# A change to a kernel

A Trainium2 kernel in raw Bass. Each change is traced through the code before it is run; then its result is given, and at the end why.

## The inputs

From the reference program:

~~~python
D_MODEL = 2048
BATCH = 1
SEQ = 256
DEPTH = 1
PLE_DIM = 256
D_FF = 5632
EPS = 1e-6
MLA_HEADS = 8
QK_NOPE = 128
QK_ROPE = 64
QK_HEAD = QK_NOPE + QK_ROPE
V_HEAD = 128
Q_LORA = 512
KV_LORA = 256
ROPE_BASE = 10000.0
Q_BLOCK = 128
MLA_OUT = MLA_HEADS * V_HEAD
MLA_IN = Q_LORA + KV_LORA + QK_ROPE
RWKV_HEAD = 64
RWKV_HEADS = 16
RWKV_DIM = RWKV_HEADS * RWKV_HEAD
DECAY_LORA = 64
AAA_LORA = 64
GATE_LORA = 128
GN_EPS = 64e-5
RWKV_IN = 3 * RWKV_DIM + DECAY_LORA + AAA_LORA + GATE_LORA
D_MIX = MLA_OUT + RWKV_DIM
D_IN = MLA_IN + RWKV_IN
kernel_name = "hymba_mla_rwkv7_macaron_ple"
~~~

The reference program's inputs, by name, type and shape:

~~~text
x: float32 [1, 256, 2048]
p: float32 [1, 1, 256, 256]
norm_ffn1: float32 [1, 2048]
w1_gate: float32 [1, 2048, 5632]
w1_up: float32 [1, 2048, 5632]
w1_down: float32 [1, 5632, 2048]
norm_mix: float32 [1, 2048]
w_in: float32 [1, 2048, 4160]
q_a_norm: float32 [1, 512]
w_q_b: float32 [1, 512, 1536]
kv_a_norm: float32 [1, 256]
w_kv_b: float32 [1, 256, 2048]
q_norm: float32 [1, 192]
k_norm: float32 [1, 192]
mu_shift: float32 [1, 3328]
w0: float32 [1, 1024]
w_w2: float32 [1, 64, 1024]
a0: float32 [1, 1024]
w_a2: float32 [1, 64, 1024]
w_g2: float32 [1, 128, 1024]
k_k: float32 [1, 1024]
k_a: float32 [1, 1024]
r_k: float32 [1, 16, 64]
ln_x_w: float32 [1, 1024]
ln_x_b: float32 [1, 1024]
w_out: float32 [1, 2048, 2048]
norm_ffn2: float32 [1, 2048]
w2_gate: float32 [1, 2048, 5632]
w2_up: float32 [1, 2048, 5632]
w2_down: float32 [1, 5632, 2048]
norm_ple: float32 [1, 2048]
w_ple_gate: float32 [1, 2048, 2048]
w_ple_proj: float32 [1, 256, 2048]
~~~

## The kernel

This version passes the check below. Parts that the changes do not touch are left out, as marked.

~~~python
from contextlib import ExitStack
import numpy as np
import concourse.bass as bass
from concourse import mybir
F32 = mybir.dt.float32
F32R = mybir.dt.float32r
U32 = mybir.dt.uint32
ALU = mybir.AluOpType
ACT = mybir.ActivationFunctionType
X_AXIS = mybir.AxisListType.X
P = 128
SEQ, D, FF, PLE = 256, 2048, 5632, 256
TT = SEQ // P
# ... lines 14 to 17 left out
Q_LORA, KV_LORA = 512, 256
MLA_IN = Q_LORA + KV_LORA + ROPE
RH, RN = 16, 64
# ... lines 21 to 24 left out
EPS, GN_EPS = 1e-6, 64e-5
CHUNK = 64
NCHUNK = SEQ // CHUNK
# ... lines 28 to 41 left out
PROJ = FFN2 + FFN_BLOCKS
GATE = PROJ + 2
BLOCKS = GATE + 16
def block_width(n):
    if WIN <= n < QB:
# ... lines 47 to 53 stand in the diff
    rate = -np.exp(-0.5)
    parts = {
        "ident": s == t,
        "cum_in": rate * (same & (s <= t)),
        "cum_ex": rate * (same & (s < t)),
        "cum_all": rate * ((s // CHUNK) == np.arange(2)[None, :]),
        "mask_b": np.concatenate([-1.0 * (same & (s < t)), same & (s <= t)], 1),
        "mask_k": np.concatenate([same & (s < t), same & (s <= t)], 1),
        "mask_bt": -1.0 * (same & (s > t)),
        "two_heads": (s // RN) == (t // RN),
# ... lines 64 to 80 left out
def hybrid_layer(nc, table, w, out, DEBUG=None):
    where = constant_table()[1]
    ctx = ExitStack()
    with ctx:
# ... lines 85 to 104 left out
        HT = base[0]
# ... lines 106 to 114 left out
        def const(name):
            a, n = where[name]
            return con[:, a:a + n]
# ... lines 118 to 160 left out
        alpha = sb("alpha", [P, TT, 256])
        B_ = sb("B_", [P, TT, 256])
        Kd = sb("Kd", [P, TT, 256])
        R_ = sb("R_", [P, TT, 256])
        vv = sb("vv", [P, TT, 256])
        gg = sb("gg", [P, TT, 256])
        bonus = sb("bonus", [P, TT, 256])
        lnc = sb("lnc", [P, 2, 256])
# ... lines 169 to 171 left out
        X = sb("X", [P, 8, P], at=HT)
        Q = sb("Q", [P, 8, P], at=HT + 4096)
        XT = sb("XT", [P, 8, P])
        AB = sb("AB", [P, 8, 256])
        AK = sb("AK", [P, 8, 256])
        FT = sb("FT", [P, 8, P])
        PCM = sb("PCM", [P, NCHUNK, 2, P])
# ... lines 179 to 181 left out
        U = sb("U", [P, TT, 256])
        S = sb("S", [P, 2, P])
        oo = sb("oo", [P, TT, 256])
        tmp = sb("tmp", [P, TT, 256])
        hsg = sb("hsg", [P, 2, 8])
        wl3 = sb("wl3", [P, 3, 256])
        hsf = sb("hsf", [P, 2, 8])
        pc = sb("pc", [P, 2, NCHUNK])
        base[0] = WHI0
        zz = sb("zz", [P, TT, 3, 256])
        pv3 = sb("pv3", [P, TT, 3, 256])
        gc = sb("gc", [P, 6, 256])
        aa = sb("aa", [P, TT, 256])
        sigw = sb("sigw", [P, TT, 256])
        ggn = sb("ggn", [P, TT, 256])
# ... lines 197 to 203 left out
        bon = sb("bon", [P, TT, 256])
        assert base[0] <= WHI0 + 4 * BLK * (WHI + WLO)
        z_dram = nc.dram_tensor("z_scratch", [SEQ + 1, RWKV_IN], F32, kind="Internal").ap()
        PS = ctx.enter_context(nc.psum_tensor("PS", [P, 8, COLS], F32))
        ident = const("ident")
        def sem(name):
            return ctx.enter_context(nc.semaphore(name))
        ident_loaded, gains_loaded, x_loaded, con_loaded = map(sem, ("ident_loaded", "gains_loaded", "x_loaded", "con_loaded"))
        raw_loaded = [sem(f"raw_loaded{k}") for k in range(RAW)]
        hi_ready, lo_ready, block_used = map(sem, ("hi_ready", "lo_ready", "block_used"))
        gains_turned, banks_read = sem("gains_turned"), sem("banks_read")
        xT_turned, xT_hi_ready, xT_ready = map(sem, ("xT_turned", "xT_hi_ready", "xT_ready"))
        squares, var_ready, rstd_ready = sem("squares"), sem("var_ready"), sem("rstd_ready")
# ... lines 217 to 223 stand in the diff
        lora_mixed, lora_curved, lora_turned, lora_ready = map(sem, ("lora_mixed", "lora_curved", "lora_turned", "lora_ready"))
        lat_squares, lat_turned, lat_hi, lat_ready = map(sem, ("lat_squares", "lat_turned", "lat_hi", "lat_ready"))
        q_evac, kv_evac, q_squares, q_summed, k_squares = map(sem, ("q_evac", "kv_evac", "q_squares", "q_summed", "k_squares"))
        qkn_ready, v4_ready, qk_turned, qT_ready, kT_ready = map(sem, ("qkn_ready", "v4_ready", "qk_turned", "qT_ready", "kT_ready"))
        scored, neg_max, exps, probs_ready, probs_turned = map(sem, ("scored", "neg_max", "exps", "probs_ready", "probs_turned"))
        PT_a, PT_v, attended, head_hi, heads_out = map(sem, ("PT_a", "PT_v", "attended", "head_hi", "heads_out"))
# ... lines 230 to 236 stand in the diff
        y_done, y_ready, w1_done, w1_ready, w2_done, w2_ready = map(
            sem, ("y_done", "y_ready", "w1_done", "w1_ready", "w2_done", "w2_ready"))
        ws_done, u_ready, rs_copied, ds_done, s_ready, ou_done, ou_read = map(
            sem, ("ws_done", "u_ready", "rs_copied", "ds_done", "s_ready", "ou_done", "ou_read"))
        o_ready, o_turned = sem("o_ready"), sem("o_turned")
        proj_evac, p_loaded, p_turned, p_hi, p_ready, gate_ready, y_added, stored = map(
            sem, ("proj_evac", "p_loaded", "p_turned", "p_hi", "p_ready", "gate_ready", "y_added", "stored"))
# ... lines 244 to 247 left out
        def load_block(sp, n, src, it=0):
            kt, c = src.shape[1], src.shape[2]
            if n >= RAW:
                sp.wait_ge(lo_ready, n - RAW + 1 + 12 * it)
            sp.dma_start(raw[:, n % RAW, 0:kt * c].rearrange("p (k c) -> p k c", k=kt), src).then_inc(
                raw_loaded[n % RAW], 16)
        def split_hi(act, n, it=0):
# ... lines 255 to 261 left out
        def split_lo(dve, n, it=0):
# ... lines 263 to 270 left out
        def products(pe, n, hi, lo, kts, banks, cols, first, last, it=0):
            pe.wait_ge(lo_ready, n + 1 + 12 * it)
            wd = cols * len(banks)
            for j, kt in enumerate(kts):
                for t in range(TT):
                    for g in range(len(banks)):
                        acc = PS[:, banks[g][t], 0:cols]
# ... lines 278 to 315 left out
        def h_turn(pe, f, i, it=0):
# ... lines 317 to 323 left out
        def down(pe, f, n, i, it=0):
# ... lines 325 to 346 left out
        def silu(act, f, B, it=0):
# ... lines 348 to 351 left out
        def hT_part_hi(act, f, i, it=0):
# ... lines 353 to 370 left out
        def hidden(dve, f, n, i, it=0):
# ... lines 372 to 377 left out
        def hT_part_lo(dve, f, i, it=0):
# ... lines 379 to 382 left out
        def update_x(dve, n, j, factor, it=0):
# ... lines 384 to 445 left out
        def z_out(act, ci):
# ... lines 447 to 450 left out
            for t in range(TT):
                dst = zl[:, t, :] if ci == 0 else zm[:, t, 0:cols] if ci == 1 else zm[:, t, Q_LORA:MLA_IN] if ci == 2 \
# ... lines 453 to 455 left out
        def act_w_in(act):
            act.wait_ge(rstd_ready, 2)
            for s in range(4 * NCH):
# ... lines 459 to 472 left out
                if s == 25:
                    act.wait_ge(lat_turned, 1)
                    for kt in range(6):
                        dst = hT_hi[:, kt, :] if kt < 4 else kvT_hi[:, kt - 4, :]
# ... lines 477 to 512 left out
        def link(dve, ins, per=0, it=0):
# ... lines 514 to 583 left out
        def pe_mla(pe):
            with pe.Fori(0, HEADS // 4) as it:
# ... lines 586 to 601 left out
                for hh in range(4):
                    acc = PS[:, 2 + hh // 2, (hh % 2) * SEQ:(hh % 2 + 1) * SEQ]
# ... lines 604 to 606 left out
                for k in range(3):
                    pe.wait_ge(probs_ready, 2 * it + (1 if k == 0 else 2))
                    for hh in range(4):
                        src = sc0[:, hh, :] if k == 0 else sc1[:, hh, (k - 1) * P:k * P]
# ... lines 611 to 642 left out
        def dve_mla(dve):
            first, per = links[0], MLA_LINKS
            q4 = q[:, :, :].rearrange("p t (h d) -> p t h d", h=HEADS)
            kv4 = kv[:, :, :].rearrange("p t (h d) -> p t h d", h=HEADS)
            with dve.Fori(0, HEADS // 4) as it:
                def chain(ins):
                    link(dve, ins, per, it)
# ... lines 650 to 659 left out
                for i, (sc, n) in enumerate(((sc0, P), (sc1, SEQ))):
                    dve.wait_ge(scored, 2 * it + i + 1)
                    src = PS[:, 0, :].rearrange("p (h k) -> p h k", h=4) if i == 0 else \
# ... lines 663 to 680 left out
        GROUPS = RH // 4
        def pool_aux(pool):
            pool.wait_ge(con_loaded, 16)
            nc.gpsimd.memset(zeros[:, :], 0.0).then_inc(zero_row, 1)
            pool.wait_ge(zero_row, 1)
# ... lines 686 to 695 left out
            pool.dma_start(mul[:, :], w["mu_shift"][3 * RD:].unsqueeze(0).broadcast_to([P, LORA])).then_inc(lora_loaded, 16)
            pool.dma_start(gqk[:, 0, :], w["q_norm"].unsqueeze(0).broadcast_to([P, QK])).then_inc(gqk_loaded, 16)
            pool.dma_start(gqk[:, 1, :], w["k_norm"].unsqueeze(0).broadcast_to([P, QK])).then_inc(gqk_loaded, 16)
# ... lines 699 to 702 left out
                pool.wait_ge(z_evac, ci + 1)
                c = (ci - 3) * COLS
                pool.dma_start(z_dram[1:SEQ + 1, c:c + COLS].rearrange("(t p) c -> p t c", p=P), zst[:, ci % 2, :, :]).then_inc(
                    z_stored[ci % 2], 16)
# ... lines 707 to 723 stand in the diff
                c = bass.ds(256 * r + k * RD, 256)
                sp.dma_start(zz[:, :, k, :], z_dram[1:SEQ + 1, c].rearrange("(t p) c -> p t c", p=P)).then_inc(group_loaded, 16)
                sp.dma_start(pv3[:, :, k, :], z_dram[0:SEQ, c].rearrange("(t p) c -> p t c", p=P)).then_inc(group_loaded, 16)
                sp.dma_start(gc[:, k, :], w["mu_shift"][c].unsqueeze(0).broadcast_to([P, 256])).then_inc(group_loaded, 16)
            for k, name in enumerate(("k_k", "k_a", "r_k")):
                v = w[name] if name != "r_k" else w[name].rearrange("h n -> (h n)")
                sp.dma_start(gc[:, 3 + k, :], v[cols].unsqueeze(0).broadcast_to([P, 256])).then_inc(group_loaded, 16)
            for k, (m, b) in enumerate((("w_w2", "w0"), ("w_a2", "a0"))):
                sp.dma_start(wl3[0:64, k, :], w[m][:, cols]).then_inc(group_loaded, 16)
                sp.dma_start(wl3[64:65, k, :], w[b][cols].unsqueeze(0)).then_inc(group_loaded, 16)
            sp.dma_start(wl3[:, 2, :], w["w_g2"][:, cols]).then_inc(group_loaded, 16)
        def norm_loads(sp, r):
            for k, name in enumerate(("ln_x_w", "ln_x_b")):
                sp.dma_start(lnc[:, k, :], w[name][bass.ds(256 * r, 256)].unsqueeze(0).broadcast_to([P, 256])).then_inc(norm_loaded, 16)
        def sp_rwkv(sp):
            sp.wait_ge(z_stored[0], 48)
            sp.wait_ge(z_stored[1], 48)
            sp.wait_ge(heads_out, 2)
# ... lines 742 to 754 stand in the diff
            return a.rearrange("p s (b two l) -> p s b two l", two=2, l=l)[:, :, :, 0, :]
        HALF_BANKS = ((6, 4, 5), (7, 2, 3))
        def pe_gates(pe, r, part):
            if part == 0:
                pe.wait_ge(heads_out, 1 + r) if not isinstance(r, int) or r else pe.wait_ge(heads_out, 2)
                pe.wait_ge(group_loaded, LOADS * r + LOADS)
                for k in range(2):
                    for t in range(TT):
                        ins = nc.tensor.matmul(PS[:, k, t * 256:(t + 1) * 256], lora_t[0:65, k, t * P:(t + 1) * P],
                                               wl3[0:65, k, :], start=True, stop=True)
            elif part == 1:
                pe.wait_ge(gates_ready, 2 * r + 2)
                for t in range(TT):
                    nc.tensor.matmul(PS[:, 0, t * 256:(t + 1) * 256], lora_t[:, 2, t * P:(t + 1) * P], wl3[:, 2, :],
                                     start=True, stop=True)
                    ins = nc.tensor.matmul(PS[:, 1, t * 256:(t + 1) * 256], const("cum_in"), sigw[:, t, :], start=True, stop=True)
            else:
                pe.wait_ge(exps_ready, 5 * r + 3)
                for t in range(TT):
                    nc.tensor.matmul(PS[:, 0, t * 256:(t + 1) * 256], const("cum_ex"), sigw[:, t, :], start=True, stop=True)
                    for pr in range(2):
                        ins = nc.tensor.matmul(PS[:, 1, pr * 4 + 2 * t:pr * 4 + 2 * t + 2], sigw[:, t, pr * P:(pr + 1) * P],
                                               const("cum_all"), start=True, stop=True)
            ins.then_inc(lora_out, 1)
        def systems(lo=0, hi=8):
            return [(s, s // 4, (s // 2) % 2, s % 2) for s in range(lo, hi)]
        def pe_scores(pe, r):
            for k, src in enumerate((alpha, B_, Kd, R_)):
# ... lines 783 to 785 left out
                for pr in range(2):
                    for t in range(TT):
                        ins = nc.tensor.transpose(PS[:, k, (2 * pr + t) * P:(2 * pr + t + 1) * P],
                                                  src[:, t, pr * P:(pr + 1) * P], ident)
                ins.then_inc(turned, 1)
            pe.wait_ge(AR_a, 3 * r + 3)
            pe.wait_ge(AR_v, 3 * r + 3)
            if not isinstance(r, int):
                pe.wait_ge(ou_read, r)
            for s, t, pr, par in systems():
                ins = nc.tensor.matmul(PS[:, 4 + s // 2, (s % 2) * 256:(s % 2 + 1) * 256], BTm[:, par, pr, t * P:(t + 1) * P],
                                       ART[:, pr, t, :, :], start=True, stop=True)
                if s % 2:
                    ins.then_inc(ab_done, 1)
            for s, t, pr, par in systems():
                ins = nc.tensor.matmul(PS[:, s // 2, (s % 2) * 256:(s % 2 + 1) * 256], KTm[:, par, pr, t * P:(t + 1) * P],
                                       ART[:, pr, t, :, :], start=True, stop=True)
                if s % 2:
                    ins.then_inc(ak_done, 1)
            for s, t, pr, par in systems():
                if s % 4 == 0:
                    pe.wait_ge(ab_ready, 4 * r + s // 4 + 1)
                ins = nc.tensor.matmul(PS[:, 4 + s // 4, (s % 4) * P:(s % 4 + 1) * P], ART[:, pr, t, 0, :],
# ... lines 809 to 838 stand in the diff
            ins.then_inc(y_done, 1)
            pe.wait_ge(inv_ready, 20 * r + 20)
            for s, t, pr, par in systems():
                ins = nc.tensor.matmul(PS[:, 1 + t, (s % 4) * P:(s % 4 + 1) * P], alpha[:, t, pr * P:(pr + 1) * P], X[:, s, :],
                                       start=True, stop=True)
            ins.then_inc(w1_done, 1)
            pe.wait_ge(y_ready, 2 * r + 2)
            for s, t, pr, par in systems():
                ins = nc.tensor.matmul(PS[:, 6 + t, (s % 4) * P:(s % 4 + 1) * P], X[:, s, :], Y[:, 2 * (s // 2):2 * (s // 2) + 2, :],
                                       start=True, stop=True)
            ins.then_inc(w2_done, 1)
            pe.wait_ge(w1_ready, r + 1)
            for c in range(NCHUNK):
                t, rows = c // 2, slice((c % 2) * CHUNK, (c % 2 + 1) * CHUNK)
                pe.wait_ge(s_ready, 4 * r + c + 1)
                for pr in range(2):
                    ins = nc.tensor.matmul(PS[:, 4, pr * P:(pr + 1) * P], W1T[:, pr, t, :], S[:, pr, :], start=True, stop=True)
                ins.then_inc(ws_done, 1)
                if c:
                    pe.wait_ge(rs_copied, 4 * r + c)
# ... lines 859 to 882 stand in the diff
            ins.then_inc(o_turned, 1)
        def pe_rwkv(pe):
# ... lines 885 to 896 stand in the diff
            return a.rearrange("p (t c) -> p t c", t=TT)
        def act_gates(act, r, part):
            act.wait_ge(lora_out, 3 * r + part + 1)
            if part == 0:
                for k, dst in enumerate((sigw, aa)):
                    nc.scalar.activation(dst[:, :, :], tiles(PS[:, k, :]), ACT.Sigmoid).then_inc(gates_ready, 1)
            elif part == 1:
                nc.scalar.activation(ggn[:, :, :], tiles(PS[:, 0, :]), ACT.Copy).then_inc(exps_ready, 1)
                nc.scalar.activation(pinv[:, :, :], tiles(PS[:, 1, :]), ACT.Exp, scale=-1.0).then_inc(exps_ready, 1)
                nc.scalar.activation(pin[:, :, :], tiles(PS[:, 1, :]), ACT.Exp).then_inc(exps_ready, 1)
            else:
# ... lines 908 to 913 stand in the diff
            for par in range(2):
                rows = slice(par * RN, (par + 1) * RN)
# ... lines 916 to 935 stand in the diff
            act.wait_ge(y_done, r + 1)
            for t in range(TT):
                yt = Y[:, 4 * t:4 * t + 4, :].rearrange("p (a b) c -> p a b c", b=2)
                for par in range(2):
                    ins = nc.scalar.activation(yt[:, :, par, :], own_half(PS[:, 3 * t, :], par), ACT.Copy)
                ins.then_inc(y_ready, 1)
            act.wait_ge(w2_done, r + 1)
            for t in range(TT):
                wt = W2[:, t, :].rearrange("p (a b c) -> p a b c", a=2, b=2)
                for par in range(2):
                    ins = nc.scalar.activation(wt[:, :, par, :], own_half(PS[:, 6 + t, :], par), ACT.Copy)
                ins.then_inc(w2_ready, 1)
            for c in range(NCHUNK):
                rows = slice((c % 2) * CHUNK, (c % 2 + 1) * CHUNK)
                act.wait_ge(ws_done, 8 * r + 2 * c + 2)
                nc.scalar.activation(oo[rows, c // 2, :], PS[rows, 5, 0:256], ACT.Copy).then_inc(rs_copied, 1)
        def act_out(act, r):
            act.wait_ge(o_turned, r + 1)
            nc.scalar.activation(xT_hi[:, bass.ds(2 * r + HEADS, 2), :], PS[:, 0, :].rearrange("p (a s) -> p a s", a=2),
                                 ACT.Copy).then_inc(head_hi, 1)
        def act_rwkv(act):
# ... lines 957 to 977 stand in the diff
            def chain(ins):
                link(dve, ins, *loop)
            def tt(o, a, b, op):
# ... lines 981 to 1040 stand in the diff
                                    const("mask_bt").unsqueeze(1).broadcast_to([P, 4, P]), ALU.mult).then_inc(ft_ready, 1)
                dve.wait_ge(xinit, 2 * r + 2)
                dve.wait_ge(ft_ready, 2 * r + 2)
                dve.wait_ge(ab_ready, 4 * r + 4)
# ... lines 1045 to 1054 stand in the diff
                            if not (k and last):
# ... lines 1056 to 1063 stand in the diff
                for par in range(2):
                    rows = slice(par * RN, (par + 1) * RN)
                    src = PS[rows, 1:3, :].rearrange("p t (a q c) -> p a t q c", a=2, q=2)[:, :, :, par, :]
                    ins = v.tensor_copy(W1T[rows, :, :, :], src)
                    if par:
                        ins.then_inc(w1_ready, 1)
                    else:
                        chain(ins)
                dve.wait_ge(w2_ready, 2 * r + 2)
                for c in range(NCHUNK):
                    rows = slice((c % 2) * CHUNK, (c % 2 + 1) * CHUNK)
                    dve.wait_ge(ws_done, 8 * r + 2 * c + 1)
# ... lines 1076 to 1111 stand in the diff
                                f32(xT_hi[:, bass.ds(2 * r + HEADS, 2), :]), ALU.subtract).then_inc(heads_out, 1)
            v.memset(BTm[:, :, :, :], 0.0)
            v.memset(KTm[:, :, :, :], 0.0)
            chain(v.memset(Q[:, :, :], 0.0))
# ... lines 1116 to 1139 stand in the diff
        @block.sync
        def _(sp):
            sp.dma_start(ident, table[:, 0:P]).then_inc(ident_loaded, 16)
            for k, (name, n) in enumerate((("norm_ffn1", 16), ("norm_mix", 16), ("norm_ffn2", 16), ("norm_ple", 16),
                                           ("q_a_norm", 4), ("kv_a_norm", 2))):
# ... lines 1145 to 1148 left out
            def ffn_loads(B, g, u, d):
# ... lines 1150 to 1152 left out
                def downs(n, rows, it=0):
                    for j in range(4):
                        load_block(sp, n + j, w[d].rearrange("(k p) n -> p k n", p=P)[:, rows, j * COLS:(j + 1) * COLS], it)
                up_or_gate(g, B, slice(0, COLS))
                up_or_gate(u, B + 4, slice(0, COLS))
# ... lines 1158 to 1188 left out
        def _(pool):
# ... lines 1190 to 1197 left out
        def _(pe):
# ... lines 1199 to 1238 left out
        def _(act):
# ... lines 1240 to 1289 left out
        def _(dve):
# ... lines 1291 to 1353 left out
~~~

## The check

Each version is built for the chip and then run in the instruction-level simulator with its race detector on. The run must end, and the outputs must be finite and agree with the reference within bounds. A version can fail by a data race, a semaphore race, a deadlock, NaN or inf, wrong values, a read of memory that it has not written, or a refusal by the build. The simulator fills memory that was never written with NaN and refuses most reads of bytes that still belong to an earlier tile. The race detector takes semaphore waits and drains, with what follows from them, as order. Queue order serves between TensorE's matmuls and transposes, except in the row-tile case below; on another engine it does not order a compute instruction's write after an earlier compute instruction's read, whatever the distance. It also counts as data races, when nothing orders them, two engines on one PSUM bank and 32-partition quadrant, reads included; two matmuls from different row tiles of one tiling mode into one bank and quadrant; and two Pool instructions in which different Q7 cores both read or both write the same 16 partitions, the cores being counted from each operand's start partition. A wait on an engine's compute instruction covers its earlier compute instructions. Most reads of SBUF or PSUM bytes last written under another tensor's name are refused, padding included.

## Change 1, to the kernel above

~~~diff
--- before.py
+++ after.py
@@ -47,7 +47,7 @@
         return 4 * WIN_CHUNKS[(n - WIN) // 4][1]
     return BLK
 LEVELS = (1, 2, 4, 8, 16, 32)
-MLA_LINKS, RWKV_LINKS = 7, 28
+MLA_LINKS, RWKV_LINKS, POOL_LINKS = 7, 17, 6
 def constant_table():
     s, t = np.arange(P)[:, None], np.arange(P)[None, :]
     same = (s // CHUNK) == (t // CHUNK)
@@ -217,7 +217,7 @@
         qk_var, qk_rstd = sem("qk_var"), sem("qk_rstd")
         silu_ready, h_ready, h_turned, hT_hi_ready, hT_ready = map(
             sem, ("silu_ready", "h_ready", "h_turned", "hT_hi_ready", "hT_ready"))
-        vec, act_chain, zero_row = sem("vec"), sem("act_chain"), sem("zero_row")
+        vec, pool_chain, zero_row = sem("vec"), sem("pool_chain"), sem("zero_row")
         z_evac, lora_stored, zero_stored = sem("z_evac"), sem("lora_stored"), sem("zero_stored")
         z_stored = [sem(f"z_stored{k}") for k in range(2)]
         lora_loaded, gqk_loaded = sem("lora_loaded"), sem("gqk_loaded")
@@ -230,7 +230,9 @@
         group_loaded, norm_loaded, lora_out, gates_ready, exps_ready = map(
             sem, ("group_loaded", "norm_loaded", "lora_out", "gates_ready", "exps_ready"))
         kk_var, kk_pow, out_var, out_pow = map(sem, ("kk_var", "kk_pow", "out_var", "out_pow"))
-        front_ready, handed, turned, AR_a, AR_v = map(sem, ("front_ready", "handed", "turned", "AR_a", "AR_v"))
+        front_ready, v_handed, handed, turned, AR_a, AR_v = map(
+            sem, ("front_ready", "v_handed", "handed", "turned", "AR_a", "AR_v"))
+        shift_ready, PCM_ready, out_centred = sem("shift_ready"), sem("PCM_ready"), sem("out_centred")
         ab_done, ak_done, ft_done, ab_ready, ak_ready, ft_ready = map(
             sem, ("ab_done", "ak_done", "ft_done", "ab_ready", "ak_ready", "ft_ready"))
         xinit, inv_q, inv_qs, inv_x, inv_ready = map(sem, ("xinit", "inv_q", "inv_qs", "inv_x", "inv_ready"))
@@ -707,17 +709,58 @@
             for k in range(2):
                 pool.wait_ge(qk_var, k + 1)
                 power(ssq[:, k, :, :].rearrange("p t h -> p (t h)"), "minus_half", qk_rstd)
-            def kk_norm(r):
+            pool_rwkv(pool)
+        bonus_ready = sem("bonus_ready")
+        def bc_t(a):
+            return a.unsqueeze(1).broadcast_to([P, TT, 256])
+        def by_head(a):
+            return a.rearrange("p t (h n) -> p (t h) n", n=RN)
+        def per_head(a):
+            return a.unsqueeze(2).broadcast_to([P, 8, RN])
+        def pool_rwkv(pool):
+            g = nc.gpsimd
+            steps = [0, 0, 0]
+            def tt(o, a, b, op):
+                steps[0] += 1
+                g.tensor_tensor(o, a, b, op).then_inc(pool_chain, 1)
+                pool.wait_ge(pool_chain, steps[0] + steps[1] * steps[2] if steps[1] else steps[0])
+            def shift(r):
+                pool.wait_ge(group_loaded, LOADS * r + LOADS)
+                tt(pv3[:, :, :, :], pv3[:, :, :, :], zz[:, :, :, :], ALU.subtract)
+                tt(pv3[:, :, :, :], pv3[:, :, :, :], gc[:, 0:3, :].unsqueeze(1).broadcast_to([P, TT, 3, 256]), ALU.mult)
+                g.tensor_tensor(zz[:, :, :, :], zz[:, :, :, :], pv3[:, :, :, :], ALU.add).then_inc(shift_ready, 1)
                 pool.wait_ge(kk_var, r + 1)
                 power(hsf[:, 0, :], "half", kk_pow)
-            def out_factor(r):
+            def chunk_decay(r):
+                pool.wait_ge(exps_ready, 5 * r + 5)
+                g.tensor_tensor(PCM[:, :, :, :], const("two_heads").unsqueeze(1).unsqueeze(1).broadcast_to([P, NCHUNK, 2, P]),
+                                pc[:, :, :].rearrange("p a c -> p c a").unsqueeze(3).broadcast_to([P, NCHUNK, 2, P]),
+                                ALU.mult).then_inc(PCM_ready, 1)
+            def finish(r):
+                o_ = oo[:, :, :]
                 pool.wait_ge(out_var, r + 1)
                 power(hsg[:, 1, :], "minus_half", out_pow)
-            kk_norm(0)
+                pool.wait_ge(out_pow, r + 1)
+                pool.wait_ge(norm_loaded, 32 * r + 32)
+                tt(by_head(o_), by_head(o_), per_head(hsg[:, 1, :]), ALU.mult)
+                tt(o_, o_, bc_t(lnc[:, 0, :]), ALU.mult)
+                tt(o_, o_, bc_t(lnc[:, 1, :]), ALU.add)
+                tt(o_, o_, bonus[:, :, :], ALU.add)
+                g.tensor_tensor(o_, o_, gg[:, :, :], ALU.mult).then_inc(o_ready, 1)
+            shift(0)
+            chunk_decay(0)
+            first = steps[0]
             with pool.Fori(0, GROUPS - 1) as it:
-                kk_norm(it + 1)
-                out_factor(it)
-            out_factor(GROUPS - 1)
+                steps[1:] = [POOL_LINKS, it]
+                shift(it + 1)
+                pool.wait_ge(s_ready, 4 * it + 4)
+                chunk_decay(it + 1)
+                pool.wait_ge(handed, 2 * it + 2)
+                finish(it)
+            assert steps[0] - first == POOL_LINKS, steps[0] - first
+            steps[:] = [first + POOL_LINKS * (GROUPS - 1), 0, 0]
+            pool.wait_ge(handed, 2 * GROUPS)
+            finish(GROUPS - 1)
         def rwkv_loads(sp, r):
             cols = bass.ds(256 * r, 256)
             for k in range(3):
@@ -742,13 +785,14 @@
             rwkv_loads(sp, 0)
             norm_loads(sp, 0)
             with sp.Fori(0, GROUPS - 1) as it:
-                sp.wait_ge(handed, 3 * it + 3)
+                sp.wait_ge(v_handed, it + 1)
                 sp.wait_ge(front_ready, 4 * it + 4)
                 rwkv_loads(sp, it + 1)
                 sp.wait_ge(heads_out, 3 + it)
                 norm_loads(sp, it + 1)
         LOADS = 16 * (9 + 3 + 4 + 1)
         INV = LEVELS[1:]
+        EARLY, LATER = (0, 1), (2, 3, 4)
         def odd_cols(a, l):
             return a.rearrange("p s (b two l) -> p s b two l", two=2, l=l)[:, :, :, 1, :]
         def even_cols(a, l):
@@ -809,30 +853,37 @@
                                        BTm[:, par, pr, t * P:(t + 1) * P], start=True, stop=True)
                 if s % 4 == 3:
                     ins.then_inc(ft_done, 1)
-        def pe_inverse(pe, r, nxt):
-            for n, l in enumerate(INV):
+        def pe_inverse(pe, r, levels, nxt):
+            for n in levels:
                 for h in range(2):
                     pe.wait_ge(inv_ready, 20 * r + (2 if n == 0 else 4 * n + 2 * h))
                     for s, *_ in systems(4 * h, 4 * h + 4):
                         ins = nc.tensor.matmul(PS[:, HALF_BANKS[h][0], (s % 4) * P:(s % 4 + 1) * P], FT[:, s, :], X[:, s, :],
                                                start=True, stop=True)
                     ins.then_inc(inv_q, 1)
-                if nxt is not None and 1 <= n <= 3:
-                    pe_gates(pe, nxt, n - 1)
+                if nxt is not None and n in LATER:
+                    pe_gates(pe, nxt, n - LATER[0])
                 for h in range(2):
+                    if (n, h) == (0, 1):
+                        pe.wait_ge(ak_ready, 4 * r + 4)
                     pe.wait_ge(inv_qs, 10 * r + 2 * n + h + 1)
                     for s, *_ in systems(4 * h, 4 * h + 4):
                         ins = nc.tensor.matmul(PS[:, HALF_BANKS[h][1], (s % 4) * P:(s % 4 + 1) * P], XT[:, s, :], Q[:, s, :],
                                                start=True, stop=True)
                     ins.then_inc(inv_x, 1)
-                    if l != INV[-1]:
+                    if n < len(INV) - 1:
                         for s, *_ in systems(4 * h, 4 * h + 4):
                             ins = nc.tensor.matmul(PS[:, HALF_BANKS[h][2], (s % 4) * P:(s % 4 + 1) * P], Q[:, s, :], XT[:, s, :],
                                                    start=True, stop=True)
                         ins.then_inc(inv_x, 1)
+        def own_tokens(pe, t):
+            for s, _, pr, par in systems(4 * t, 4 * t + 4):
+                ins = nc.tensor.matmul(PS[:, 6 + t, (s % 4) * P:(s % 4 + 1) * P], AB[:, s, P:256], U[:, t, pr * P:(pr + 1) * P],
+                                       start=False, stop=True)
+            ins.then_inc(ou_done, 1)
         def pe_state(pe, r):
             pe.wait_ge(ak_ready, 4 * r + 4)
-            pe.wait_ge(handed, 3 * r + 3)
+            pe.wait_ge(v_handed, r + 1)
             for s, t, pr, par in systems():
                 ins = nc.tensor.matmul(PS[:, 3 * t, (s % 4) * P:(s % 4 + 1) * P], AK[:, s, 0:P], vv[:, t, pr * P:(pr + 1) * P],
                                        start=True, stop=True)
@@ -859,24 +910,27 @@
                 for pr in range(2):
                     ins = nc.tensor.matmul(PS[:, 5, pr * P:(pr + 1) * P], ART[:, pr, t, 1, :], S[:, pr, :], start=True, stop=True)
                 ins.then_inc(ws_done, 1)
-                pe.wait_ge(u_ready, 4 * r + c + 1)
                 if c < NCHUNK - 1:
-                    if c == 0:
-                        pe.wait_ge(w2_ready, 2 * r + 2)
                     for pr in range(2):
                         cc = slice(pr * P, (pr + 1) * P)
-                        nc.tensor.matmul(PS[:, 6, cc], B_[rows, t, cc], U[rows, t, cc], start=True, stop=False)
-                        ins = nc.tensor.matmul(PS[:, 6, cc], Kd[rows, t, cc], vv[rows, t, cc], start=False, stop=True)
+                        nc.tensor.matmul(PS[:, 0, cc], ident, S[:, pr, :], start=True, stop=False)
+                        nc.tensor.matmul(PS[:, 0, cc], Kd[rows, t, cc], vv[rows, t, cc], start=False, stop=False)
+                    pe.wait_ge(u_ready, 4 * r + c + 1)
+                    for pr in range(2):
+                        cc = slice(pr * P, (pr + 1) * P)
+                        ins = nc.tensor.matmul(PS[:, 0, cc], B_[rows, t, cc], U[rows, t, cc], start=False, stop=True)
                     ins.then_inc(ds_done, 1)
-            pe.wait_ge(s_ready, 4 * r + 4)
-            for s, t, pr, par in systems():
-                acc, cc = PS[:, 6 + t, (s % 4) * P:(s % 4 + 1) * P], slice(pr * P, (pr + 1) * P)
-                nc.tensor.matmul(acc, AB[:, s, P:256], U[:, t, cc], start=True, stop=False)
-                ins = nc.tensor.matmul(acc, AK[:, s, P:256], vv[:, t, cc], start=False, stop=True)
-            ins.then_inc(ou_done, 1)
+                if c < 2:
+                    pe.wait_ge(w2_ready, 2 * r + c + 1)
+                    for s, t_, pr, par in systems(4 * c, 4 * c + 4):
+                        nc.tensor.matmul(PS[:, 6 + c, (s % 4) * P:(s % 4 + 1) * P], AK[:, s, P:256],
+                                         vv[:, c, pr * P:(pr + 1) * P], start=True, stop=False)
+                if c == 2:
+                    own_tokens(pe, 0)
+            pe.wait_ge(u_ready, 4 * r + 4)
+            own_tokens(pe, 1)
         def pe_out(pe, r):
             pe.wait_ge(o_ready, r + 1)
-            pe.wait_ge(ak_ready, 4 * r + 8) if not isinstance(r, int) else None
             for pr in range(2):
                 for t in range(TT):
                     ins = nc.tensor.transpose(PS[:, 0, (2 * pr + t) * P:(2 * pr + t + 1) * P], oo[:, t, pr * P:(pr + 1) * P], ident)
@@ -885,12 +939,14 @@
             for part in range(3):
                 pe_gates(pe, 0, part)
             pe_scores(pe, 0)
+            pe_inverse(pe, 0, EARLY, None)
             with pe.Fori(0, GROUPS - 1) as it:
-                pe_inverse(pe, it, it + 1)
+                pe_inverse(pe, it, LATER, it + 1)
                 pe_state(pe, it)
                 pe_scores(pe, it + 1)
+                pe_inverse(pe, it + 1, EARLY, None)
                 pe_out(pe, it)
-            pe_inverse(pe, GROUPS - 1, None)
+            pe_inverse(pe, GROUPS - 1, LATER, None)
             pe_state(pe, GROUPS - 1)
             pe_out(pe, GROUPS - 1)
         def tiles(a):
@@ -908,6 +964,10 @@
                 nc.scalar.activation(pex[:, :, :], tiles(PS[:, 0, :]), ACT.Exp).then_inc(exps_ready, 1)
                 nc.scalar.activation(pc[:, :, :], PS[:, 1, 0:8].rearrange("p (a c) -> p a c", a=2), ACT.Exp).then_inc(exps_ready, 1)
         def act_scores(act, r, before):
+            if before is not None:
+                act.wait_ge(ou_done, 2 * before + 2)
+            act.wait_ge(bonus_ready, r + 1)
+            nc.scalar.activation(vv[:, :, :], zz[:, :, 2, :], ACT.Copy).then_inc(v_handed, 1)
             act.wait_ge(turned, 4 * r + 1)
             nc.scalar.activation(ART[:, :, :, 0, :], PS[:, 0, :].rearrange("p (a t c) -> p a t c", a=2, t=TT), ACT.Copy).then_inc(AR_a, 1)
             act.wait_ge(turned, 4 * r + 2)
@@ -916,20 +976,21 @@
                 nc.scalar.activation(BTm[rows, par, :, :], PS[rows, 1, :].rearrange("p (a c) -> p a c", a=2), ACT.Copy).then_inc(AR_a, 1)
             for dst in (X, XT):
                 nc.scalar.activation(dst[:, :, :], ident.unsqueeze(1).broadcast_to([P, 8, P]), ACT.Copy).then_inc(xinit, 1)
+        def act_hand_over(act, r, before):
             if before is not None:
                 act.wait_ge(o_ready, before + 1)
-            for dst, src in ((gg, ggn[:, :, :]), (bonus, bon[:, :, :]), (vv, zz[:, :, 2, :])):
-                act.wait_ge(bonus_ready, r + 1)
-                nc.scalar.activation(dst[:, :, :], src, ACT.Copy).then_inc(handed, 1)
-        def act_inverse(act, r, nxt):
-            for n, l in enumerate(INV):
+            for dst, src in ((gg, ggn), (bonus, bon)):
+                nc.scalar.activation(dst[:, :, :], src[:, :, :], ACT.Copy).then_inc(handed, 1)
+        def act_inverse(act, r, levels, nxt):
+            for n in levels:
+                l = INV[n]
                 for h in range(2):
                     act.wait_ge(inv_q, 10 * r + 2 * n + h + 1)
                     nc.scalar.activation(odd_cols(Q[:, 4 * h:4 * h + 4, :], l),
                                          odd_cols(PS[:, HALF_BANKS[h][0], :].rearrange("p (s c) -> p s c", s=4), l),
                                          ACT.Copy).then_inc(inv_qs, 1)
-                if nxt is not None and 1 <= n <= 3:
-                    act_gates(act, nxt, n - 1)
+                if nxt is not None and n in LATER:
+                    act_gates(act, nxt, n - LATER[0])
         def own_half(bank, par):
             return bank.rearrange("p (a b c) -> p a b c", a=2, b=2)[:, :, par, par * RN:(par + 1) * RN]
         def act_state(act, r):
@@ -957,21 +1018,18 @@
             for part in range(3):
                 act_gates(act, 0, part)
             act_scores(act, 0, None)
+            act_hand_over(act, 0, None)
+            act_inverse(act, 0, EARLY, None)
             with act.Fori(0, GROUPS - 1) as it:
-                act_inverse(act, it, it + 1)
+                act_inverse(act, it, LATER, it + 1)
                 act_state(act, it)
                 act_scores(act, it + 1, it)
+                act_inverse(act, it + 1, EARLY, None)
+                act_hand_over(act, it + 1, it)
                 act_out(act, it)
-            act_inverse(act, GROUPS - 1, None)
+            act_inverse(act, GROUPS - 1, LATER, None)
             act_state(act, GROUPS - 1)
             act_out(act, GROUPS - 1)
-        bonus_ready = sem("bonus_ready")
-        def bc_t(a):
-            return a.unsqueeze(1).broadcast_to([P, TT, 256])
-        def by_head(a):
-            return a.rearrange("p t (h n) -> p (t h) n", n=RN)
-        def per_head(a):
-            return a.unsqueeze(2).broadcast_to([P, 8, RN])
         def dve_rwkv(dve):
             v = nc.vector
             loop = [0, 0]
@@ -981,60 +1039,51 @@
                 chain(v.tensor_tensor(o, a, b, op))
             def front(r, step):
                 r_, k_, v_ = zz[:, :, 0, :], zz[:, :, 1, :], zz[:, :, 2, :]
-                if step == 0:
-                    dve.wait_ge(group_loaded, LOADS * r + LOADS)
-                    tt(pv3[:, :, :, :], pv3[:, :, :, :], zz[:, :, :, :], ALU.subtract)
-                elif step == 1:
-                    tt(pv3[:, :, :, :], pv3[:, :, :, :], gc[:, 0:3, :].unsqueeze(1).broadcast_to([P, TT, 3, 256]), ALU.mult)
-                elif step == 2:
-                    tt(zz[:, :, :, :], zz[:, :, :, :], pv3[:, :, :, :], ALU.add)
-                elif step == 3:
+                if step == 1:
+                    dve.wait_ge(shift_ready, r + 1)
                     tt(kk[:, :, :], k_, bc_t(gc[:, 3, :]), ALU.mult)
                     tt(tmn[:, :, :], kk[:, :, :], kk[:, :, :], ALU.mult)
                     v.reduce_sum(hsf[:, 0, :], by_head(tmn[:, :, :]), axis=X_AXIS).then_inc(kk_var, 1)
-                elif step == 4:
+                elif step == 2:
                     dve.wait_ge(kk_pow, r + 1)
                     chain(v.tensor_scalar(hsf[:, 0, :], hsf[:, 0, :], 1e-12, None, ALU.max))
                     chain(v.reciprocal(hsf[:, 0, :], hsf[:, 0, :]))
                     tt(by_head(kk[:, :, :]), by_head(kk[:, :, :]), per_head(hsf[:, 0, :]), ALU.mult)
-                elif step == 5:
+                elif step == 3:
                     dve.wait_ge(gates_ready, 2 * r + 2)
                     chain(v.scalar_tensor_tensor(tmn[:, :, :], aa[:, :, :], -1.0, bc_t(gc[:, 4, :]), ALU.add, ALU.mult))
                     chain(v.scalar_tensor_tensor(k2[:, :, :], tmn[:, :, :], 1.0, k_, ALU.add, ALU.mult))
                     tt(bb[:, :, :], kk[:, :, :], aa[:, :, :], ALU.mult)
-                elif step == 6:
+                elif step == 4:
                     tt(tmn[:, :, :], r_, k2[:, :, :], ALU.mult)
                     tt(tmn[:, :, :], tmn[:, :, :], bc_t(gc[:, 5, :]), ALU.mult)
-                elif step == 7:
+                elif step == 5:
                     chain(v.reduce_sum(hsf[:, 1, :], by_head(tmn[:, :, :]), axis=X_AXIS))
                     v.tensor_tensor(bon[:, :, :].rearrange("p t (h n) -> p t h n", n=RN), v_.rearrange("p t (h n) -> p t h n", n=RN),
                                     hsf[:, 1, :].rearrange("p (t h) -> p t h", t=TT).unsqueeze(3).broadcast_to([P, TT, 4, RN]),
                                     ALU.mult).then_inc(bonus_ready, 1)
-            STEPS = 8
+            STEPS = 6
             def with_decay(r):
                 dve.wait_ge(exps_ready, 5 * r + 5)
                 for o, a, b in ((alpha, pex, kk), (B_, bb, pinv), (Kd, pinv, k2)):
                     v.tensor_tensor(o[:, :, :], a[:, :, :], b[:, :, :], ALU.mult).then_inc(front_ready, 1)
                 v.tensor_tensor(R_[:, :, :], pin[:, :, :], zz[:, :, 0, :], ALU.mult).then_inc(front_ready, 1)
-                tt(PCM[:, :, :, :], const("two_heads").unsqueeze(1).unsqueeze(1).broadcast_to([P, NCHUNK, 2, P]),
-                   pc[:, :, :].rearrange("p a c -> p c a").unsqueeze(3).broadcast_to([P, NCHUNK, 2, P]), ALU.mult)
             def joins(l, k, n):
                 return const(f"join{l}")[:, 64 * k:64 * k + 64].rearrange("p (b l) -> p b l", l=l).unsqueeze(1).broadcast_to(
                     [P, n, 64 // l, l]).bitcast(U32)
-            def scores(r, before):
+            def scores(r):
                 dve.wait_ge(turned, 4 * r + 3)
                 for par in range(2):
                     rows = slice(par * RN, (par + 1) * RN)
                     v.tensor_copy(KTm[rows, par, :, :], PS[rows, 2, :].rearrange("p (a c) -> p a c", a=2)).then_inc(AR_v, 1)
                 dve.wait_ge(turned, 4 * r + 4)
                 v.tensor_copy(ART[:, :, :, 1, :], PS[:, 3, :].rearrange("p (a t c) -> p a t c", a=2, t=TT)).then_inc(AR_v, 1)
-                for dst, mask, done, ready, b0 in ((AB, "mask_b", ab_done, ab_ready, 4), (AK, "mask_k", ak_done, ak_ready, 0)):
+                def masked(dst, mask, done, ready, b0):
                     for g in range(4):
                         dve.wait_ge(done, 4 * r + g + 1)
                         v.tensor_tensor(dst[:, 2 * g:2 * g + 2, :], PS[:, b0 + g, :].rearrange("p (s c) -> p s c", s=2),
                                         const(mask).unsqueeze(1).broadcast_to([P, 2, 256]), ALU.mult).then_inc(ready, 1)
-                    if before is not None:
-                        out_norm(before, 0 if dst is AB else 1)
+                masked(AB, "mask_b", ab_done, ab_ready, 4)
                 for g in range(2):
                     dve.wait_ge(ft_done, 2 * r + g + 1)
                     v.tensor_tensor(FT[:, 4 * g:4 * g + 4, :], PS[:, 4 + g, :].rearrange("p (s c) -> p s c", s=4),
@@ -1045,10 +1094,11 @@
                 v.memset(gate_step[:, 2:3], 0.0)
                 v.copy_predicated(odd_cols(X[:, :, :], 1), joins(1, 0, 8), odd_cols(AB[:, :, 0:P], 1)).then_inc(inv_ready, 1)
                 v.copy_predicated(even_cols(XT[:, :, :], 1), joins(1, 1, 8), even_cols(FT[:, :, :], 1)).then_inc(inv_ready, 1)
-            def inverse(r, nxt):
-                for n, l in enumerate(INV):
+                masked(AK, "mask_k", ak_done, ak_ready, 0)
+            def inverse(r, levels, nxt, before):
+                for n in levels:
+                    l, last = INV[n], n == len(INV) - 1
                     for h in range(2):
-                        last = l == INV[-1]
                         dve.wait_ge(inv_x, 18 * r + 4 * n + (h + 1 if last else 2 * h + 2))
                         v.memset(gate_step[:, h:h + 1], 0.0)
                         for k, (dst, cols_) in enumerate(((X, odd_cols), (XT, even_cols))):
@@ -1056,8 +1106,10 @@
                                 src = PS[:, HALF_BANKS[h][1 + k], :].rearrange("p (s c) -> p s c", s=4)
                                 v.copy_predicated(cols_(dst[:, 4 * h:4 * h + 4, :], l), joins(l, k, 4),
                                                   cols_(src, l)).then_inc(inv_ready, 1)
-                        if nxt is not None and 2 * n + h < STEPS:
-                            front(nxt, 2 * n + h)
+                        if nxt is not None:
+                            front(nxt, 2 * (n - LATER[0]) + h)
+                        if before is not None and (n, h) == (0, 0):
+                            out_centre(before)
             def state(r):
                 v.memset(S[:, :, :], 0.0).then_inc(s_ready, 1)
                 dve.wait_ge(w1_done, r + 1)
@@ -1076,36 +1128,28 @@
                     v.scalar_tensor_tensor(U[rows, c // 2, :], PS[rows, 4, 0:256], -1.0, W2[rows, c // 2, :],
                                            ALU.mult, ALU.subtract).then_inc(u_ready, 1)
                     if c < NCHUNK - 1:
+                        if c == 0:
+                            dve.wait_ge(PCM_ready, r + 1)
                         dve.wait_ge(ds_done, 3 * r + c + 1)
-                        sv = S[:, :, :]
-                        tt(sv, sv, PS[:, 6, 0:256].rearrange("p (a c) -> p a c", a=2), ALU.add)
-                        v.tensor_tensor(sv, sv, PCM[:, c, :, :], ALU.mult).then_inc(s_ready, 1)
+                        v.tensor_tensor(S[:, :, :], PS[:, 0, 0:256].rearrange("p (a c) -> p a c", a=2), PCM[:, c, :, :],
+                                        ALU.mult).then_inc(s_ready, 1)
             def add_inner(r):
-                dve.wait_ge(ou_done, r + 1)
                 dve.wait_ge(rs_copied, 4 * r + 4)
                 for t in range(TT):
+                    dve.wait_ge(ou_done, 2 * r + t + 1)
                     for par in range(2):
                         o = oo[:, t, :].rearrange("p (a b c) -> p a b c", a=2, b=2)[:, :, par, :]
                         ins = v.tensor_tensor(o, o, own_half(PS[:, 6 + t, :], par), ALU.add)
                 ins.then_inc(ou_read, 1)
                 dve.wait_ge(ou_read, r + 1)
-            def out_norm(r, part):
+            def out_centre(r):
                 o_ = oo[:, :, :]
-                if part == 0:
-                    chain(v.reduce_sum(hsg[:, 0, :], by_head(o_), axis=X_AXIS))
-                    chain(v.tensor_scalar(hsg[:, 0, :], hsg[:, 0, :], 1.0 / RN, None, ALU.mult))
-                    tt(by_head(o_), by_head(o_), per_head(hsg[:, 0, :]), ALU.subtract)
-                    tt(tmp[:, :, :], o_, o_, ALU.mult)
-                    chain(v.reduce_sum(hsg[:, 1, :], by_head(tmp[:, :, :]), axis=X_AXIS))
-                    v.tensor_scalar(hsg[:, 1, :], hsg[:, 1, :], 1.0 / RN, GN_EPS, ALU.mult, ALU.add).then_inc(out_var, 1)
-                else:
-                    dve.wait_ge(out_pow, r + 1)
-                    dve.wait_ge(norm_loaded, 32 * r + 32)
-                    tt(by_head(o_), by_head(o_), per_head(hsg[:, 1, :]), ALU.mult)
-                    tt(o_, o_, bc_t(lnc[:, 0, :]), ALU.mult)
-                    tt(o_, o_, bc_t(lnc[:, 1, :]), ALU.add)
-                    tt(o_, o_, bonus[:, :, :], ALU.add)
-                    v.tensor_tensor(o_, o_, gg[:, :, :], ALU.mult).then_inc(o_ready, 1)
+                chain(v.reduce_sum(hsg[:, 0, :], by_head(o_), axis=X_AXIS))
+                chain(v.tensor_scalar(hsg[:, 0, :], hsg[:, 0, :], 1.0 / RN, None, ALU.mult))
+                tt(by_head(o_), by_head(o_), per_head(hsg[:, 0, :]), ALU.subtract)
+                tt(tmp[:, :, :], o_, o_, ALU.mult)
+                chain(v.reduce_sum(hsg[:, 1, :], by_head(tmp[:, :, :]), axis=X_AXIS))
+                v.tensor_scalar(hsg[:, 1, :], hsg[:, 1, :], 1.0 / RN, GN_EPS, ALU.mult, ALU.add).then_inc(out_var, 1)
             def out_lo(r):
                 dve.wait_ge(head_hi, 3 + r)
                 v.tensor_tensor(xT_lo[:, bass.ds(2 * r + HEADS, 2), :], PS[:, 0, :].rearrange("p (a s) -> p a s", a=2),
@@ -1116,24 +1160,25 @@
             for step in range(STEPS):
                 front(0, step)
             with_decay(0)
-            scores(0, None)
+            scores(0)
+            inverse(0, EARLY, None, None)
             first = links[0]
             with dve.Fori(0, GROUPS - 1) as it:
                 loop[:] = [RWKV_LINKS, it]
-                inverse(it, it + 1)
+                inverse(it, LATER, it + 1, None)
                 state(it)
                 with_decay(it + 1)
                 add_inner(it)
-                scores(it + 1, it)
+                scores(it + 1)
+                inverse(it + 1, EARLY, None, it)
                 out_lo(it)
             assert links[0] - first == RWKV_LINKS, links[0] - first
             links[0] = first + RWKV_LINKS * (GROUPS - 1)
             loop[:] = [0, 0]
-            inverse(GROUPS - 1, None)
+            inverse(GROUPS - 1, LATER, None, None)
             state(GROUPS - 1)
             add_inner(GROUPS - 1)
-            out_norm(GROUPS - 1, 0)
-            out_norm(GROUPS - 1, 1)
+            out_centre(GROUPS - 1)
             out_lo(GROUPS - 1)
         def cols_of(name, c, n, k0, k1):
             return w[name].rearrange("(k p) n -> p k n", p=P)[:, k0:k1, c:c + n]
~~~

### Trace

1. The diff in order.
- Constants: `RWKV_LINKS` 28→17, new `POOL_LINKS` 6. Semaphores: `act_chain` is replaced by `pool_chain`; `v_handed`, `shift_ready`, `PCM_ready` and `out_centred` are new.
- Pool: `pool_rwkv` takes the token shift (`pv3`, `zz`), `PCM`, and the end of the norm on `oo`.
- SP: reloads wait on `v_handed`.
- PE: the inverse is split into `EARLY` (0,1) and `LATER` (2,3,4). The state update accumulates S, Kd·vv and B_·U in bank 0. The inner output accumulates in banks 6 and 7, AK half early and AB half in `own_tokens`.
- ACT: `vv` is handed over in `act_scores`, `gg` and `bonus` in `act_hand_over`.
- DVE: `front` has six steps, AK is masked after the first inverse level, S comes from bank 0 times `PCM`, and `out_centre` replaces `out_norm`.

2. Do the link counts match? DVE per trip: `front` steps 1 to 5 chain 2+3+3+2+1 = 11, the first W1T copy 1, `out_centre` 5, which makes 17. Pool per trip: shift 2, finish 4, which makes 6. Before the loop Pool has 2; the tail restarts at 2+6·3 = 20. Both asserts hold.

3. Can the engines block each other at the new hand-overs? In trip 0, ACT `act_scores(1, 0)` waits `ou_done` 2 and `bonus_ready` 2. PE gives the first two increments in `own_tokens(0)` and `own_tokens(1)`. `front(1, 5)` gives the second bonus at level 4. That front needs `shift_ready` 2 and `kk_pow` 2 from Pool `shift(1)`, which needs the second group load. SP issues that load after `v_handed` 1 and `front_ready` 4, both from the prologue. Pool then waits `s_ready` 4 (memset plus three updates), `exps_ready` 10 and `handed` 2, all reachable. `finish(0)` needs `out_var` 1, given by `out_centre(0)` inside `inverse(1, EARLY, None, 0)`. ACT waits `o_ready` 1 only after its early levels. The last trip and tail have the same form, ending with `handed` 8. No cycle is found.

4. Is the early inverse safe beside the AK scores in banks 0 to 3? Half 0 uses 6, 4, 5. Half 1 uses 7, 2, 3 and has `pe.wait_ge(ak_ready, 4 * r + 4)` before banks 2 and 3. The DVE masks AK before it waits `inv_x`, and PE issues all AK products before level 0. This closes.

5. Is `pc` overwritten while Pool reads it for `PCM`? ACT writes `pc` of group r+1 at level 4, after PE part 2. PE has by then waited `inv_ready` 20r+16, later on DVE than `front(r+1, 1)` at level 2. That step waited `shift_ready` r+2, which follows `chunk_decay(r)` on Pool and covers it. `PCM` itself is rewritten only after `s_ready` 4·it+4. Both close.

6. Does ACT rewrite `ggn` after its own read with only queue order? `act_hand_over` reads `ggn`; part 1 of the next gates writes it. PE part 1 waits the later `gates_ready` increments from ACT, and ACT waits `lora_out` from PE. That round trip covers the read. `bon` is covered by the DVE wait on `gates_ready` in step 3.

7. Bank 0 in `pe_state`: does an engine still hold it? The Y copies are closed by the wait on `y_ready` 2r+2. Each S update reads bank 0 and increments `s_ready`, which PE awaits before the next chunk. The 64-row operands alternate between rows 0–63 and 64–127 across chunks, and the same wait separates the two row tiles. No bank conflict appears. `pe_out` writes bank 0 after the ak wait of step 4 and `o_ready`.

8. What do the flags do in that bank? For group 0, chunk 0, the issue order is:
- pr 0: `matmul(PS[:, 0, cc], ident, S[:, pr, :], start=True, stop=False)` on columns 0–127, then Kd·vv with `start=False`, which adds.
- pr 1: the ident product with `start=True` on columns 128–255, then Kd·vv.
- After `u_ready`: B_·U with `start=False`, columns 0–127, then 128–255.

The Trainium skill's PSUM page states that a first matmul clears the written bits of the whole 2 KiB bank on each quadrant it writes, not only its own columns. All outputs here span 128 partitions, so all four quadrants are covered. The pr 1 start therefore clears the bits of columns 0–127 while their group is open. Nothing sets them again before B_·U for pr 0.

9. The consequence: B_·U for pr 0 meets clear bits and overwrites. Columns 0–127 become B_·U alone; S and Kd·vv are lost. Columns 128–255 keep their bits and get the full sum. The removed lines completed each pr's start and accumulate pair before the next start, so a later clear touched no open sum. In chunk 0 S is zero, but Kd·vv is not, so S after chunk 0 is already wrong for pair 0, and the loss repeats for c = 1 and 2.

10. Banks 6 and 7: at c = 0 the loop over `systems(0, 4)` issues four AK·vv products into bank 6 at columns 0, 128, 256 and 384, each `start=True, stop=False`. After the fourth, only columns 384–511 have set bits. `own_tokens(pe, 0)` at c == 2 issues AB·U with `start=False`. Systems 0, 1 and 2 overwrite their AK·vv; only system 3 adds. At c = 1, bank 7 does the same for systems 4 to 7. The removed code started and finished each system before the next start. Could the inverse's bits restore the sums? No: each start clears the bank whatever was set before.

11. Do the wrong sums reach an output? `add_inner` adds banks 6 and 7 into `oo`, which is then normalised, gated, transposed and projected. Three quarters of the local AK·vv term goes missing, in every group. The lost data is replaced by finite products of written operands, so neither NaN nor an unwritten read follows. Nothing orders or blocks on values.

12. Remaining points. Pool operands are all SBUF, so the ban on PSUM for Pool is kept; `bonus` and `gg` are written before `handed`. `norm_loaded` 32r+32 comes after `heads_out` 2+r. `bonus_ready` is defined before the block functions run. Whether the omitted lines still name `act_chain` cannot be told.

13. Weighing: synchronisation, counts and bank ownership close where printed. The certain fault on every schedule is the clearing of open accumulation groups, in bank 0 for pair 0 and in banks 6 and 7 for three systems of four. By the PSUM page no error is raised by it on the chip; the comparison with the reference should find finite values outside the bounds.

Verdict before the run: it gives wrong values (chance of passing: 7 in 100).

### Result

The version failed with a data race.

~~~text
PsumBankConflict: PSUM bank conflict (core 0): Activation READ(PS) and the earlier PE WRITE(PS) both use PSUM bank 0, partitions 0-31, and nothing orders them: the earlier instruction is PE instruction #4648 and engine Activation is only synchronized with PE instructions through #4639.
Prior Instruction I-2945 :  PE Matmult wait:S[v_handed]>=R[PE_tmp_2820] out=[dt.float32@PS_set:[[4096, 128], [1, 128]]] in=[dt.float32@vv_102_set:[[512, 128], [1, 128]], dt.float32@AK_113_set:[[2048, 128], [1, 128]]] start_tensor_calc=True stop_tensor_calc=True tile_size=(128, 128) tile_position=(0, 0) 
Current Instruction I-5507 : ACT Activation wait:S[lora_out]>=R[Activation_tmp_5504] out=[dt.float32@pex_135_set:[[512, 128], [1, 512]]] in=[dt.float32@PS_set:[[4096, 128], [1, 512]], 0, 1, 0] func=ActivationFunctionType.Exp  update:S[exps_ready]++1
~~~

## Trying a fix

PE instruction #4648 is the Y product of `pe_state`, waiting on `v_handed` and writing bank 0. Activation, ordered with PE only through #4639, then reads bank 0 into `pex` in `act_gates` part 2. Moving the gates to `LATER` puts part 2 at level 4, the last. PE next waits only for `inv_qs` increments that ACT issues before those reads, and `ak_ready` and `v_handed` are older. Formerly level 4's `inv_qs` waits followed part 2. A repair needs PE to await both reads, `exps_ready` 5·nxt+5; the end of `pe_inverse` serves every caller and spares the tail, which has no next group. Steps 8 to 10 name a second fault, mended too: each open sum gets its own bank or finishes before the next start.

~~~diff
--- before.py
+++ after.py
@@ -877,8 +877,12 @@
                                                    start=True, stop=True)
                         ins.then_inc(inv_x, 1)
-        def own_tokens(pe, t):
+            if nxt is not None:
+                pe.wait_ge(exps_ready, 5 * nxt + 5)
+        def own_tokens(pe, r, t):
+            pe.wait_ge(w2_ready, 2 * r + t + 1)
             for s, _, pr, par in systems(4 * t, 4 * t + 4):
-                ins = nc.tensor.matmul(PS[:, 6 + t, (s % 4) * P:(s % 4 + 1) * P], AB[:, s, P:256], U[:, t, pr * P:(pr + 1) * P],
-                                       start=False, stop=True)
+                acc, cc = PS[:, 6 + t, (s % 4) * P:(s % 4 + 1) * P], slice(pr * P, (pr + 1) * P)
+                nc.tensor.matmul(acc, AK[:, s, P:256], vv[:, t, cc], start=True, stop=False)
+                ins = nc.tensor.matmul(acc, AB[:, s, P:256], U[:, t, cc], start=False, stop=True)
             ins.then_inc(ou_done, 1)
         def pe_state(pe, r):
@@ -914,20 +918,15 @@
                     for pr in range(2):
                         cc = slice(pr * P, (pr + 1) * P)
-                        nc.tensor.matmul(PS[:, 0, cc], ident, S[:, pr, :], start=True, stop=False)
-                        nc.tensor.matmul(PS[:, 0, cc], Kd[rows, t, cc], vv[rows, t, cc], start=False, stop=False)
+                        nc.tensor.matmul(PS[:, pr, 0:P], ident, S[:, pr, :], start=True, stop=False)
+                        nc.tensor.matmul(PS[:, pr, 0:P], Kd[rows, t, cc], vv[rows, t, cc], start=False, stop=False)
                     pe.wait_ge(u_ready, 4 * r + c + 1)
                     for pr in range(2):
                         cc = slice(pr * P, (pr + 1) * P)
-                        ins = nc.tensor.matmul(PS[:, 0, cc], B_[rows, t, cc], U[rows, t, cc], start=False, stop=True)
+                        ins = nc.tensor.matmul(PS[:, pr, 0:P], B_[rows, t, cc], U[rows, t, cc], start=False, stop=True)
                     ins.then_inc(ds_done, 1)
-                if c < 2:
-                    pe.wait_ge(w2_ready, 2 * r + c + 1)
-                    for s, t_, pr, par in systems(4 * c, 4 * c + 4):
-                        nc.tensor.matmul(PS[:, 6 + c, (s % 4) * P:(s % 4 + 1) * P], AK[:, s, P:256],
-                                         vv[:, c, pr * P:(pr + 1) * P], start=True, stop=False)
                 if c == 2:
-                    own_tokens(pe, 0)
+                    own_tokens(pe, r, 0)
             pe.wait_ge(u_ready, 4 * r + 4)
-            own_tokens(pe, 1)
+            own_tokens(pe, r, 1)
         def pe_out(pe, r):
             pe.wait_ge(o_ready, r + 1)
@@ -1132,6 +1131,5 @@
                             dve.wait_ge(PCM_ready, r + 1)
                         dve.wait_ge(ds_done, 3 * r + c + 1)
-                        v.tensor_tensor(S[:, :, :], PS[:, 0, 0:256].rearrange("p (a c) -> p a c", a=2), PCM[:, c, :, :],
-                                        ALU.mult).then_inc(s_ready, 1)
+                        v.tensor_tensor(S[:, :, :], PS[:, 0:2, 0:P], PCM[:, c, :, :], ALU.mult).then_inc(s_ready, 1)
             def add_inner(r):
                 dve.wait_ge(rs_copied, 4 * r + 4)
~~~

ACT gives five `exps_ready` increments per group and needs only PE's `lora_out` for the last two, so the new wait is reachable and ends both gate reads before Y. Bank 1 is free for the state after `w1_ready`, and `s_ready` guards its reuse. Each open sum now has its own bank or is finished before the next start. The remaining risk is another ordering fault, possibly in left-out lines, that the first message hid. Chance of passing: 77 in 100.

The patched version passed the check.

The passing run confirms that PE's wait on `exps_ready` orders the bank 0 reads; the patched version was not run on a chip. The patch cures the fault. It gives up the overlap of Y with the gate reads and the early AK·vv products, now issued in `own_tokens`. Bank 1's `pc` read is covered by the same wait. No run tested the accumulation hunks alone, so no run proves their need, which rests on the written-bits rule of the PSUM page.

## Why change 1 failed

The check counts two engines on one PSUM bank and quadrant, reads included, as a race unless waits or drains order them. The Trainium skill's PSUM page agrees that a TensorE write meeting a ScalarE read there at the same time raises an error, and that the reader mostly gets wrong data. A late read would also find overwritten values, so a chip run can be harmed, depending on timing. Before the change part 2 sat at level 3, and the next level's `inv_qs` wait covered its reads.

The trace in hindsight. Step 7 went wrong. It asked who still holds bank 0 and answered "The Y copies are closed by the wait on `y_ready` 2r+2", which starts after the Y products are written. It never asked who held the bank before those products, and concluded "No bank conflict appears". Step 5 had already placed part 2 at level 4, but followed only `pc`. Setting `pe_gates(pe, nxt, n - LATER[0])` beside ACT's order, `inv_qs` copies and then `act_gates`, would have shown the gap. Step 13's claim that synchronisation and bank ownership close is false too. By the same gap, W1 in bank 1 had no wait on the `pc` read (not run).

Steps 8 to 10 stand by the PSUM page: open sums in banks 0, 6 and 7 lose terms. The failing run did not get to show it, and the patched version removed it together with the race.

To carry over. When PSUM reads move later in a pipeline, find the wait that covered them and check that some wait or drain, direct or through another engine, still orders them before another engine's next write to the same bank and quadrant.
